# A change to a kernel

A Trainium2 kernel in raw Bass. Each change is traced through the code before it is run; then its result is given, and at the end why.

## The inputs

From the reference program:

~~~python
D_MODEL = 2048
BATCH = 1
SEQ = 512
DEPTH = 1
CONV_WIDTH = D_MODEL // 2
CONV_KERNEL = 31
N_HEADS = 8
HEAD_DIM = D_MODEL // (4 * N_HEADS)
V_DIM = 2 * HEAD_DIM
ATTN_WIDTH = N_HEADS * V_DIM
QK_WIDTH = 2 * N_HEADS * HEAD_DIM
Q_BLOCK = 128
NORM_EPS = 1e-6
SPLITS = (CONV_WIDTH, CONV_WIDTH, CONV_WIDTH, QK_WIDTH, QK_WIDTH, ATTN_WIDTH, ATTN_WIDTH, D_MODEL, D_MODEL)
IN_WIDTH = 3 * CONV_WIDTH + 2 * QK_WIDTH + 2 * ATTN_WIDTH + 2 * D_MODEL
_first_inputs = first_inputs
_narrow_inputs = first_inputs
CTX_LEN = 256
GRID_W = 64
D_MIX = D_MODEL
D_GDN = D_MIX // 2
D_RWKV = D_MIX - D_GDN
GDN_HEAD = 128
GDN_HEADS = D_GDN // GDN_HEAD
RWKV_HEAD = 64
RWKV_HEADS = D_RWKV // RWKV_HEAD
CONV_K = 5
CHUNK = 64
LORA_W = 96
LORA_A = 96
EPS = 1e-6
GN_EPS = 64e-5
GDN_COLS = 4 * D_GDN + 4 * GDN_HEADS
RWKV_SHIFT_COLS = 3 * D_RWKV + 2 * LORA_W + 2 * LORA_A
RWKV_COLS = RWKV_SHIFT_COLS + D_RWKV
IN_COLS = GDN_COLS + RWKV_COLS
_first_inputs_2 = second_inputs
def setup_inputs(seed=0):
    out = dict(first_inputs(seed))
    for name, value in second_inputs(seed + 1).items():
        if name != "x":
            out[name + "_2"] = value
    return out
def setup_inputs(seed=0):
    import zlib
    import numpy as np
    out = dict(_drawn_inputs(seed))
    spreads = {}
    factors = {'gdn_a_log_2': 2.824,
     'gdn_norm_g_2': 2.85,
     'rwkv_k_k_2': 2.701,
     'rwkv_gn_g_2': 2.968,
     'rwkv_gn_b_2': 3.024}
    for name, (base, spread) in spreads.items():
        noise = np.random.default_rng([zlib.crc32(name.encode()), seed]).standard_normal(out[name].shape)
        drawn = base * np.exp(spread * noise) if base else spread * noise
        out[name] = jnp.asarray(drawn.astype(out[name].dtype))
    for name, factor in factors.items():
        out[name] = (out[name] * factor).astype(out[name].dtype)
    return out
~~~

## The kernel

This version passes the check below. Parts that the changes do not touch are left out, as marked.

~~~python
import math
from contextlib import ExitStack
import numpy as np
import concourse.bass as bass
from concourse import mybir
F32 = mybir.dt.float32
F32R = mybir.dt.float32r
ALU = mybir.AluOpType
ACT = mybir.ActivationFunctionType
AX = mybir.AxisListType
P = 128
D = 2048
# ... lines 13 to 21 left out
CK = 31
# ... lines 23 to 28 left out
NCH = TA // C
NCC = TC // C
# ... lines 31 to 35 left out
GW = 1024
# ... lines 37 to 40 left out
SYS = NCH * (RH + GH)
BATCH = NCH * GH
class Link:
    def __init__(self, eng, sem):
        self.eng, self.sem, self.base, self.n, self.i, self.per = eng, sem, 0, 0, None, 0
    def __call__(self, ins):
        ins.then_inc(self.sem, 1)
        self.n += 1
        at = self.base + self.n
        self.eng.wait_ge(self.sem, at if self.i is None else self.i * self.per + at)
    def enter(self, i, per):
        self.base, self.n, self.i, self.per = self.base + self.n, 0, i, per
    def leave(self, times):
        assert self.n == self.per, f"the body signals {self.n} times, not {self.per}"
        self.base, self.n, self.i = self.base + times * self.per, 0, None
# ... lines 56 to 80 left out
CT = CW // P
PAD = CK - 1
TILES_HEAD = 6
# ... lines 84 to 127 left out
    link(nc.gpsimd.affine_select(out=k.ident[:], in_=k.ident[:], compare_op=ALU.not_equal, fill=1.0,
                                 base=0, pattern=[[-1, P]], channel_multiplier=1))
# ... lines 130 to 136 left out
        link(nc.gpsimd.affine_select(out=m, in_=m, compare_op=ALU.is_ge, fill=0.0, base=-strict,
                                     pattern=[[sign, C]], channel_multiplier=-sign))
# ... lines 139 to 144 left out
class Opening:
# ... lines 146 to 149 left out
    def __init__(self, nc, st, k, x, w, c, vectors, xs, hT):
# ... lines 151 to 163 left out
        names = ("c_in", "zeroed", "act_ok", "vec_in", "pick_ok", "mm", "taken", "cols", "cols_ok", "squared", "var", "root", "normed", "tr",
                 "out", "high", "low", "chain", "achain", "pchain")
# ... lines 166 to 184 left out
    def squares(self, act_e):
        link = Link(act_e, self.s["achain"])
# ... lines 187 to 209 left out
    def normalise(self, dve):
        nc, link = self.nc, Link(dve, self.s["chain"])
# ... lines 212 to 218 left out
        self.link = link
    def columns(self, dve, b):
# ... lines 221 to 224 left out
        for part in range(2):
            self.link(nc.vector.tensor_tensor(self.sc[:, part, ks], self.ps_c[:, part, ks], self.vec[:, part, ks], ALU.add))
# ... lines 227 to 245 left out
    def turn_columns(self, pe, i):
        b, part = divmod(i, 2)
        if i == 0:
            pe.wait_ge(self.s["pick_ok"], 1)
        if part == 0 and b > 0:
            pe.wait_ge(self.s["cols_ok"], b)
        pe.wait_ge(self.s["taken"], i + 1)
        for j in range(4):
            last = self.nc.tensor.matmul(self.ps_c[:, part, 4 * b + j:4 * b + j + 1], self.sums[:, i % 2, j * P:(j + 1) * P], self.pick[:],
                                         start=True, stop=True)
        last.then_inc(self.s["cols"], 1)
    def turn(self, pe, b):
        if b == 0:
            pe.wait_ge(self.k.ident_ok, 1)
        for kt in range(4 * b, 4 * b + 4):
            if b > 0:
                pe.wait_ge(self.s["out"], kt - 3)
            for t in range(TT):
                if kt == 0:
                    pe.wait_ge(self.s["normed"], t + 1)
                last = self.nc.tensor.matmul(self.ps_t[:, kt % 4, t * P:(t + 1) * P], self.xs[:, t, kt * P:(kt + 1) * P], self.k.ident[:],
                                             start=True, stop=True)
            last.then_inc(self.s["tr"], 1)
def opening(nc, k, a, proj, xs, hT):
    with Stage(nc, "open") as st:
        k.ident_ok = st.sem("ident_ok")
        m = Opening(nc, st, k, a["x"][0], a["w_ada_groups"], a["c_columns"], a["opening_vectors"], xs, hT)
        with nc.Block() as block:
# ... lines 274 to 281 left out
            def _(pool):
                m.clear(pool)
                build_constants(nc, pool, Link(pool, m.s["pchain"]), k)
            @block.tensor
            def _(pe):
                for i in range(2 * m.PAIRS):
                    for q in range(m.QUARTERS):
                        m.multiply(pe, m.QUARTERS * i + q)
                    if i % 2 == 0:
                        m.turn(pe, i // 2)
# ... lines 292 to 316 left out
class Conv:
    def __init__(self, nc, st, k, conv_w, conv_b, cn_g, cn_b, convT, room, scratch, ps):
# ... lines 319 to 324 left out
        self.sq = room
        self.cz = room
        self.mean, self.rstd = scratch
        names = ("loaded", "u_done", "gated", "sums", "mean_ok", "centred", "squared", "var", "root", "normed", "acted", "z_used", "chain")
# ... lines 329 to 335 left out
    def start(self, dve):
        self.link = Link(dve, self.s["chain"])
# ... lines 338 to 349 left out
    def taps_of(self, dve, proj, i, part):
        link, nc = self.link, self.nc
        acc, u = self.convT[:, i, :], self.up[:, i % 2]
        first, end = (1 + 5 * part if part else 0), min(CK, 6 + 5 * part)
        if part == 0:
# ... lines 355 to 357 left out
        for j in range(first, end):
# ... lines 359 to 362 left out
        if part == 5:
# ... lines 364 to 375 left out
        at = self.convT[:, 4 * half:4 * half + 4]
# ... lines 377 to 398 left out
        at = self.convT[:, 4 * half:4 * half + 4]
# ... lines 400 to 415 left out
class Attention:
    def __init__(self, nc, st, k, lams, subln_g, attnT, room):
# ... lines 418 to 425 left out
        self.sc = room[:, 0:4].rearrange("p (b m) n -> p b m n", b=2)
        self.aT = room[:, 4:8]
# ... lines 428 to 433 left out
        names = ("loaded", "dist_ok", "lam_a", "lam_v", "sc_done", "biased", "exped", "weights", "tr", "tr_out", "v_tr", "v_out",
                 "pv", "o_sq", "ms", "var", "root", "o_out", "chain", "achain", "pchain")
# ... lines 436 to 441 left out
    def distances(self, pool):
        nc, link = self.nc, Link(pool, self.s["pchain"])
# ... lines 444 to 447 left out
        link(nc.gpsimd.affine_select(out=self.dist[:], in_=self.dist[:], compare_op=ALU.is_ge, fill=-1e30, base=T - P,
                                     pattern=[[-1, 2 * T - P]], channel_multiplier=1))
        pool.sem_inc(self.s["dist_ok"], 1)
    def start_act(self, act_e):
        self.alink = Link(act_e, self.s["achain"])
# ... lines 453 to 455 left out
    def start(self, dve):
        nc, lam, lam_in = self.nc, self.lam, self.lam_in
        link = self.link = Link(dve, self.s["chain"])
# ... lines 459 to 546 left out
        nc, link, sc, stat = self.nc, self.link, self.sc, self.stat
# ... lines 548 to 558 left out
        nc, link, sc = self.nc, self.link, self.sc
# ... lines 560 to 572 left out
        nc, link = self.nc, self.link
        dve.wait_ge(self.s["root"], h + 1)
        at = self.attnT[:, h, :]
# ... lines 576 to 581 left out
class Modulator:
# ... lines 583 to 585 left out
    def __init__(self, nc, st, k, parts):
# ... lines 587 to 594 left out
        names = ("v_in", "v_ok", "v_act", "mm", "sums", "rows", "taken", "chain")
        self.s = {n: st.sem("m_" + n) for n in names}
        self.w_in, self.stored = st.sems("mw_in", 2), st.sem("mstored")
        self.blocks = [(w.rearrange("(g j p) c -> g p j c", p=P, j=self.GROUP), c, mod, rows)
                       for _, w, mod, rows, first, end in parts for c in range(first, end, self.COLS)]
# ... lines 600 to 607 left out
    def choose(self, dve):
        link = Link(dve, self.s["chain"])
# ... lines 610 to 621 left out
    def multiply(self, pe, m):
        if m == 0:
            pe.wait_ge(self.s["v_act"], 1)
        if m % 4 == 0 and m > 0:
            pe.wait_ge(self.s["rows"], m // 4)
# ... lines 627 to 639 left out
    def store(self, act_e, b):
        _, c, mod, rows = self.blocks[b]
# ... lines 642 to 644 left out
        self.nc.scalar.activation(self.row[:], self.ps[0:4, 1, :], ACT.Copy).then_inc(self.s["rows"], 1)
        act_e.wait_ge(self.s["rows"], b + 1)
        act_e.dma_start(mod[:, c:c + self.COLS], self.row[rows]).then_inc(self.stored, 16)
# ... lines 648 to 666 left out
def conv_at(n):
    i, part = divmod(n - 2, TILES_HEAD)
    return (i, part) if n >= 2 and i < CT else None
def front(nc, k, a, hT, proj, convT, attnT, p1, mod1, mod2):
    with Stage(nc, "front") as st:
        room = st.sb("room", [P, CT, T])
        proj.ps = st.ps("ps", [P, 2, BANK])
        attn = Attention(nc, st, k, (a["lam_q1"][0], a["lam_k1"][0], a["lam_q2"][0], a["lam_k2"][0]), a["subln_g"][0], attnT, room)
        conv = Conv(nc, st, k, a["conv_w"][0], a["conv_b"][0], a["cn_g"][0], a["cn_b"][0], convT, room, (attn.sq[:], attn.rstd[:]), attn.ps_m[:])
# ... lines 676 to 792 left out
class Merge:
    CT, UNITS, ROOM = CW // P, 2 * (D // P), 4
# ... lines 795 to 950 left out
class Middle:
    CT2 = TC // P
    TURN = 16
    def __init__(self, nc, st, k, w, a, mod1, mod2, x1, hT, hc, merged):
# ... lines 955 to 961 left out
        self.part = self.y[:, 2:4]
# ... lines 963 to 965 left out
        self.rows = st.sb("rows", [KT, 4, P])
# ... lines 967 to 972 left out
        names = ("gate_in", "gate_ok", "rows_in", "cols_tr", "cols_ok", "ctx_in", "c_sq", "c_var", "c_root", "c_normed", "c_tr", "c_out",
                 "c_high", "c_low", "squared", "var1", "root1", "x_in", "x1_ok", "sq2", "var2", "root2", "normed", "tr", "out", "high",
                 "low", "stored", "chain", "achain")
# ... lines 976 to 985 left out
    def load_gate(self, sp):
        first = 2 * D
        for to, row in ((self.gate[:], self.mod1[0, first:first + D]), (self.part[:, 0], self.a["b_ada"][0, first:first + D]),
                        (self.part[:, 1], self.a["g_post"][0])):
            sp.dma_start(to, row.partition_broadcast(P)).then_inc(self.s["gate_in"], 16)
    def load_rows(self, sp):
        sp.dma_start(self.vec[:], self.a["middle_vectors"]).then_inc(self.s["rows_in"], 16)
        for j in range(2):
            sp.dma_start(self.rows[:, 2 * j:2 * j + 2, :], self.mod2[j, 0:2 * D].rearrange("(s k n) -> k s n", s=2, k=KT)).then_inc(self.s["rows_in"], 16)
# ... lines 995 to 1007 left out
    def begin(self, dve):
        self.dlink = Link(dve, self.s["chain"])
    def make_gate(self, dve, part):
        if part == 0:
            dve.wait_ge(self.s["gate_in"], 48)
        self.link(self.nc.vector.tensor_tensor(self.gate[:], self.gate[:], self.part[:, part], (ALU.add, ALU.mult)[part]))
        if part == 1:
            dve.sem_inc(self.s["gate_ok"], 1)
    def turn_rows(self, pe):
        pe.wait_ge(self.s["rows_in"], 48)
        for j in range(4):
            last = self.nc.tensor.matmul(self.side[:, 0, j * KT:(j + 1) * KT], self.rows[:, j, :], self.k.ident[0:KT, 0:KT], start=True, stop=True)
# ... lines 1020 to 1029 left out
    def ctx_squares(self, act_e):
        act_e.wait_ge(self.s["ctx_in"], 16 * self.CT2)
        link = Link(act_e, self.s["achain"])
# ... lines 1033 to 1108 left out
        at = slice(t, t + 1)
# ... lines 1110 to 1112 left out
        at = slice(t, t + 1)
# ... lines 1114 to 1116 left out
        at = slice(t, t + 1)
# ... lines 1118 to 1122 left out
    def turn(self, pe):
        one = lambda kt, t: self.nc.tensor.matmul(self.turned(kt)[:, t * P:(t + 1) * P], self.x[:, t, kt * P:(kt + 1) * P], self.k.ident[:],
                                                  start=True, stop=True)
        for t in range(TT):
            pe.wait_ge(self.s["normed"], t + 1)
            for kt in range(8):
                last = one(kt, t)
                if t == TT - 1:
                    last.then_inc(self.s["tr"], 1)
        for kt in range(8, KT):
            pe.wait_ge(self.s["out"], kt - 7)
            for t in range(TT):
                last = one(kt, t)
            last.then_inc(self.s["tr"], 1)
# ... lines 1137 to 1150 left out
def middle(nc, k, a, mod1, mod2, x1, hT, hc, merged):
    with Stage(nc, "mid") as st:
# ... lines 1153 to 1155 left out
        with nc.Block() as block:
# ... lines 1157 to 1171 left out
            def _(pe):
# ... lines 1173 to 1179 left out
                m.turn(pe)
# ... lines 1181 to 1235 left out
class Closing:
    def __init__(self, nc, st, w, a, mod2, x1, out):
# ... lines 1238 to 1246 left out
        names = ("gate_in", "gain_in", "gate_ok", "z_in", "sum_ok", "squared", "weighed", "var", "root", "inv_ok", "stored", "chain")
        self.s = {n: st.sem("c_" + n) for n in names}
        self.done = st.sems("done", 2)
    def load(self, sp):
        first = 2 * D
        sp.dma_start(self.gate[:], self.mod2[0, first:first + D].partition_broadcast(P)).then_inc(self.s["gate_in"], 16)
        sp.dma_start(self.gain[:], self.a["b_ada_2"][0, first:first + D].partition_broadcast(P)).then_inc(self.s["gate_in"], 16)
# ... lines 1254 to 1287 left out
    def variance(self, dve):
        nc, link = self.nc, Link(dve, self.s["chain"])
# ... lines 1290 to 1372 left out
GATE_ROWS = 2 * 32
class Projection2:
# ... lines 1375 to 1400 left out
    def multiply(self, pe, n):
# ... lines 1402 to 1405 left out
        for h, first, end in ((self.h[0], 0, T), (self.h[1], T, TA)):
            if end > TILES2[n][3]:
                continue
            for kt in range(KT):
                for term, (x, y) in enumerate(TERMS):
                    last = self.nc.tensor.matmul(self.ps[0:width, n % 3, first:end], self.wb[:, n % 2, x, kt, 0:width],
# ... lines 1412 to 1414 left out
class DeltaGates:
    def __init__(self, nc, st, k, gT, dt_bias, a_log, room):
        self.nc, self.k, self.gT, self.sources, self.gx = nc, k, gT, (dt_bias, a_log), room
# ... lines 1418 to 1429 left out
    def start(self, dve):
        link = self.link = Link(dve, self.s["dchain"])
# ... lines 1432 to 1435 left out
    def take(self, act_e, proj):
        link = self.alink = Link(act_e, self.s["achain"])
# ... lines 1438 to 1444 left out
    def spread(self, pe, proj):
        pe.wait_ge(proj.ev, 1)
        pe.wait_ge(self.s["placed"], 1)
        for first, end in ((0, T), (T, TA)):
            last = self.nc.tensor.matmul(proj.ps[:, 0, first:end], self.place[:], self.flat[:, first:end], start=True, stop=True)
        last.then_inc(self.s["spread"], 1)
    def magnitude(self, dve, proj):
        nc, link, x, e = self.nc, self.link, self.gT[0:GATE_ROWS, :], self.gx[:, 0, :]
# ... lines 1453 to 1461 left out
    def series(self, dve, part):
        nc, link = self.nc, self.link
        x, (e, y, acc) = self.gT[0:GATE_ROWS, :], (self.gx[:, n, :] for n in range(3))
        if part == 0:
# ... lines 1466 to 1468 left out
        elif part == 1:
# ... lines 1470 to 1474 left out
        elif part == 2:
# ... lines 1476 to 1482 left out
    def add_up(self, dve, d):
        nc, link = self.nc, self.link
        RUN, RUNS = 16, C // 16
        rows = slice(32 * d, 32 * d + 32)
        v = self.gT[rows, :].rearrange("p (m n) -> p m n", n=RUN)
        at = lambda n, size: size - 1 - n if d else n
# ... lines 1489 to 1491 left out
        v = self.gT[rows, :].rearrange("p (c b n) -> p c b n", b=RUNS, n=RUN)
        before = self.gx[rows, 0, 0:NCH * RUNS].rearrange("p (c b) -> p c b", b=RUNS)
# ... lines 1494 to 1502 left out
class ShortConv:
    def __init__(self, nc, st, p2, conv_w, out):
# ... lines 1505 to 1508 left out
        self.s = {n: st.sem("cv_" + n) for n in ("loaded", "conv", "silu", "chain")}
# ... lines 1510 to 1517 left out
    def start(self, dve):
        self.link = Link(dve, self.s["chain"])
# ... lines 1520 to 1557 left out
class Shift:
    def __init__(self, nc, st, p2, mu):
# ... lines 1560 to 1563 left out
        self.s = {n: st.sem("mx_" + n) for n in ("loaded", "mixed", "chain", "tick")}
# ... lines 1565 to 1567 left out
    def start(self, pool):
        self.link = Link(pool, self.s["chain"])
# ... lines 1570 to 1585 left out
    def mix(self, pool, proj, n):
        nc, link, m, (_, col, _, w) = self.nc, self.link, MIX2.index(n), TILES2[n]
        tile, x, dx = (col - OFF_R) // P, self.x[:, m % 3], self.dx
        pool.wait_ge(proj.ev, TAKEN2[n + 1])
        for p, rows, q in self.pieces(tile):
            r = slice(p, p + rows)
            gx, gd = (y[r, 0:T].rearrange("p (a b) -> p a b", b=GRID) for y in (x, dx))
            sub = lambda to, a, b: link(nc.gpsimd.tensor_tensor(to, a, b, ALU.subtract))
            def neg(to, a):
                pool.sem_inc(self.s["tick"], 1)
# ... lines 1596 to 1616 left out
        pool.sem_inc(self.s["tick"], 1)
# ... lines 1618 to 1624 left out
class InverseNorms:
    ROWS = 2 * GH + RH
    GROUP = 4
    def __init__(self, nc, st, k, k_k, norms):
# ... lines 1629 to 1636 left out
        self.s = {n: st.sem("n_" + n) for n in ("loaded", "ready", "squared", "summed", "taken", "folded", "var", "root", "inv", "stored", "chain")}
    def load(self, sp):
        sp.dma_start(self.kk[:], self.k_k).then_inc(self.s["loaded"], 16)
    def start(self, dve):
        nc, at = self.nc, self.ROWS - 1
        link = self.link = Link(dve, self.s["chain"])
# ... lines 1643 to 1668 left out
    def add(self, pe, n):
# ... lines 1670 to 1678 left out
        for first, end, at, tiles in parts:
            for g in range(self.GROUP):
# ... lines 1681 to 1685 left out
                last = self.nc.tensor.matmul(self.ps[self.ROWS * g:self.ROWS * (g + 1), first:end], pick, self.sq[:, g, at:at + end - first],
# ... lines 1687 to 1691 left out
    def fold_groups(self, pe):
        pe.wait_ge(self.s["taken"], 1)
        for first, end in ((0, T), (T, TA)):
            last = self.nc.tensor.matmul(self.ps[0:self.ROWS, first:end], self.fold[:], self.sq[:, 0, first:end], start=True, stop=True)
# ... lines 1696 to 1727 left out
def second(nc, k, a, hT, hc, gates_scr, p2, norms, ahead):
    with Stage(nc, "in2") as st:
# ... lines 1730 to 1732 left out
        room = out[0:GATE_ROWS].rearrange("p a b -> p (a b)")[:, 0:3 * TA].rearrange("p (a b) -> p a b", b=TA)
        gates = DeltaGates(nc, st, k, gT, a["gdn_dt_bias_2"][0], a["gdn_a_log_2"][0], room)
# ... lines 1735 to 1834 left out
R_PARTS = (("home", C, R_AT + 2 * C, NCH), ("read", R_AT + 3 * C, C, T // C), ("turn", R_AT + 4 * C, 2 * C, NCH),
           ("mix", R_AT + 6 * C, 2 * C, T // C))
R_COLS = R_AT + 8 * C
class DeltaInputs:
    AT = 85120
    def __init__(self, st, p2, norms, gates_scr):
        self.p2, self.norms, self.gates_scr = p2, norms, gates_scr
        at = self.AT
# ... lines 1843 to 1847 left out
        self.g_in, self.n_in = st.sem("g_in"), st.sem("n_in")
        self.x_in, self.stored = st.sems("x_in", 3), st.sems("g_stored", 2)
    def load_common(self, sp):
        sp.dma_start(self.gT[:], self.gates_scr).then_inc(self.g_in, 16)
        sp.dma_start(self.inv[:], self.norms).then_inc(self.n_in, 16)
    def load(self, sp, i):
        for j, (x, width) in enumerate(((self.q, T), (self.k, TA), (self.v, TA))):
            rows = slice(i * P + j * GW, (i + 1) * P + j * GW)
            sp.dma_start(x[:, i % 3], self.p2[rows, 0:width]).then_inc(self.x_in[i % 3], 16)
# ... lines 1857 to 1859 left out
class DeltaPrep:
    ROWS = InverseNorms.ROWS
    def __init__(self, nc, st, k, given, g_scr, systems):
        self.nc, self.k, self.given, self.g_scr, self.systems = nc, k, given, g_scr, systems
# ... lines 1864 to 1891 left out
    def start(self, dve):
        nc, ident = self.nc, self.k.ident
        link = self.link = Link(dve, self.s["dchain"])
# ... lines 1895 to 1923 left out
    def scales(self, pe, i):
        if i == 0:
            pe.wait_ge(self.s["sel_ok"], 2)
            pe.wait_ge(self.given.n_in, 16)
# ... lines 1928 to 2006 left out
    def start_act(self, act_e):
        self.alink = Link(act_e, self.s["achain"])
# ... lines 2009 to 2026 left out
    def store(self, sp, i):
# ... lines 2028 to 2032 left out
        for d in range(2):
# ... lines 2034 to 2037 left out
            rows = self.systems[d, 0:NCH * GH, :].rearrange("(c h) (s t) -> h s c t", h=GH, t=C)
            sp.dma_start(rows[i:i + 1].rearrange("h s c t -> (h s) c t"),
                         self.nb[64 * d:64 * d + 64, u]).then_inc(self.stored[u], 16)
def delta_prep(nc, k, given, ahead, g_scr, systems):
    with Stage(nc, "gprep") as st:
        m = DeltaPrep(nc, st, k, given, g_scr, systems)
# ... lines 2044 to 2050 left out
                    if i == 4:
                        ahead.load_common(sp)
                    if i >= 5:
                        ahead.load(sp, i - 5)
            @block.tensor
            def _(pe):
                m.turn_gates(pe)
                for i in range(GH):
                    m.broadcast(pe, i, 0)
                    if i > 0:
                        m.turn_keys(pe, i - 1)
                    m.scales(pe, i)
                    m.broadcast(pe, i, 1)
                    m.products(pe, i)
                    m.turn_values(pe, i)
                m.turn_keys(pe, GH - 1)
            @block.scalar
            def _(act_e):
                m.start_act(act_e)
                for i in range(GH):
                    m.from_start(act_e, i, 0)
                    m.from_start(act_e, i, 1)
                    m.exponentials(act_e, i)
                    m.values_out(act_e, i)
            @block.vector
            def _(dve):
                m.start(dve)
                for i in range(GH):
                    m.differences(dve, i, 0)
                    if i == 0:
                        m.select(dve)
                    else:
                        m.tails(dve, i - 1)
                    m.scale_keys(dve, i)
                    m.heads(dve, i, 0)
                    m.differences(dve, i, 1)
                    m.hold(dve, i)
                    m.heads(dve, i, 1)
                    m.weights(dve, i)
                m.tails(dve, GH - 1)
HC = C // 2
BLOCK = HC * C + HC
class Solver:
    AT = 85120
    def __init__(self, st, name, room=None):
        if room is None:
            room = st.sb(f"{name}n", [BATCH, 2 * BLOCK + HC * HC // 2], at=self.AT)
        self.n, self.tmp = room[:, 0:2 * BLOCK], room[:, 2 * BLOCK:2 * BLOCK + HC * HC // 2]
        self.n_in, self.again, self.y_out, self.chain, self.tick = (
            st.sem(name + x) for x in ("n_in", "again", "y_out", "chain", "tick"))
        self.rows = self.n[:, 0:C * C]
def substitute(ops, link, m, d, steps):
    y = m.n.rearrange("p (b r) -> p b r", r=BLOCK)[:, :, 0:HC * C].rearrange("p b (i j) -> p b i j", j=C)
    if steps.start == 0:
        link(ops.memset(m.rows[:, 0:C * C:C + 1], 2.0))
    for step in steps:
        j = HC - 1 - step if d else step
        a, after = (slice(j, HC), slice(0, j)) if d else (slice(0, j + 1), slice(j + 1, HC))
        na, ni = step + 1, HC - 1 - step
        t = m.tmp[:, 0:2 * na * ni].rearrange("p (b x y) -> p b x y", b=2, y=ni)
        link(ops.tensor_tensor(t, y[:, :, a, j:j + 1].to_broadcast([BATCH, 2, na, ni]),
                               y[:, :, j:j + 1, after].to_broadcast([BATCH, 2, na, ni]), ALU.mult))
        link(ops.tensor_tensor(y[:, :, a, after], y[:, :, a, after], t, ALU.subtract))
def turn(eng, ops, link, m, d):
    eng.sem_inc(m.tick, 1)
    link(ops.memset(m.rows[:, 0:C * C:C + 1], 1.0))
    full = m.rows.rearrange("p (i j) -> p i j", j=C)
    lo, hi = slice(0, HC), slice(HC, C)
    near, far = (hi, lo) if d else (lo, hi)
    flip = lambda x: x.rearrange("p i j -> p j i")
    link(ops.tensor_copy(full[:, far, near], flip(full[:, near, far])))
    link(ops.tensor_copy(full[:, near, far], flip(full[:, near, near])))
def rows_of(systems, batch, d):
    return systems[d, batch * BATCH:(batch + 1) * BATCH, :]
SPLIT = 20
def begin(nc, pool, link, m, systems, batch, d, before):
    pool.dma_start(m.rows, rows_of(systems, batch, d)).then_inc(m.n_in, 16)
    pool.wait_ge(m.n_in, before * 16 + 16)
    substitute(nc.gpsimd, link, m, d, range(0, SPLIT))
def end(nc, pool, link, m, systems, batch, d):
    substitute(nc.gpsimd, link, m, d, range(SPLIT, HC - 1))
    turn(pool, nc.gpsimd, link, m, d)
    pool.sem_inc(m.tick, 1)
    pool.dma_start(rows_of(systems, batch, d), m.rows).then_inc(m.y_out, 16)
STEPS = [(T // C + i, NCH - 1 - i, False) for i in range(NCC)] + [(i, T // C - 1 - i, True) for i in range(T // C)]
def quarter(half, d):
    r = HC * d
    own = slice(64 * half + r, 64 * half + r + HC)
    other = slice(64 * half + HC - r, 64 * half + C - r)
    return own, other, slice(HC - r, C - r), slice(r, r + HC)
class RwkvInputs:
    AT = 179424
    def __init__(self, st, p2, norms, w_up, a_up, vectors):
        self.p2, self.norms, self.ups, self.vectors = p2, norms, (w_up, a_up), vectors
        at = self.AT
# ... lines 2146 to 2152 left out
        self.r, self.k, self.v = ([y[:, first:end] for y in x] for first, end in ((0, T), (T, T + TA), (T + TA, T + 2 * TA)))
# ... lines 2154 to 2161 left out
    def load(self, sp, i):
        u = i % 3
        rows = lambda at: slice(at + i * P, at + (i + 1) * P)
        sp.dma_start(self.r[u], self.p2[rows(OFF_R), 0:T]).then_inc(self.x_in[u], 16)
        sp.dma_start(self.k[u], self.p2[rows(OFF_R + GW), :]).then_inc(self.x_in[u], 16)
        sp.dma_start(self.v[u], self.p2[rows(OFF_R + 2 * GW), :]).then_inc(self.x_in[u], 16)
        for d in range(2):
            for j, w in enumerate(self.ups):
                sp.dma_start(self.up[:, u, j, d, :], w[d][:, rows(0)]).then_inc(self.x_in[u], 16)
# ... lines 2171 to 2177 left out
class RwkvPrep:
# ... lines 2179 to 2182 left out
    def __init__(self, nc, st, k, given, r_scr, v_scr, bonus, systems):
        self.nc, self.k, self.given, self.r_scr, self.v_scr, self.bonus_out, self.systems = nc, k, given, r_scr, v_scr, bonus, systems
# ... lines 2185 to 2195 left out
        self.obs = [st.sb(f"ob{u}", [P, NCH, R_COLS], at=Solver.AT + 18688 + u * 4 * NCH * R_COLS) for u in range(3)]
# ... lines 2197 to 2199 left out
        names = ("low_ok", "sel_ok", "x_free", "norms", "keyed", "zw", "za", "w_out", "a_out",
                 "g_ok", "exped", "ops_ok", "mb", "mk", "m_out", "tokb", "tokk", "tokv", "b_out", "k_out", "v_out",
                 "bon_ps", "bon_ok", "vchain", "achain", "tick")
# ... lines 2203 to 2212 left out
    def start(self, dve):
        nc = self.nc
        link = self.link = Link(dve, self.s["vchain"])
# ... lines 2216 to 2223 left out
    def start_act(self, act_e):
        self.alink = Link(act_e, self.s["achain"])
# ... lines 2226 to 2299 left out
    def mask(self, dve, i, d, name):
# ... lines 2301 to 2303 left out
        first = self.ob(i, d)[:, :, col:col + C]
        both = bass.AP(first.tensor, first.offset, [first.ap[0], first.ap[1], [other - col, 2], first.ap[2]])
# ... lines 2306 to 2315 left out
    def products(self, pe, sem, lhs, rhs, ps, width):
        pe.sem_inc(self.s["tick"], 1)
# ... lines 2318 to 2378 left out
    def store(self, sp, i, d):
# ... lines 2380 to 2382 left out
        for h in range(2):
            rows = self.systems[d, NCH * GH:SYS, :].rearrange("(q h c) (s t) -> (q h) s c t", c=NCH, h=2, t=C)
            sp.dma_start(rows[2 * i + h:2 * i + h + 1].rearrange("q s c t -> (q s) c t"),
# ... lines 2386 to 2400 left out
def rwkv_prep(nc, k, before, given, ahead, solver, r_scr, v_scr, bonus, systems):
    with Stage(nc, "rprep") as st:
        m = RwkvPrep(nc, st, k, given, r_scr, v_scr, bonus, systems)
        with nc.Block() as block:
            @block.gpsimd
            def _(pool):
                link = solver.link = Link(pool, solver.chain)
                before.finish(pool)
                for n, (batch, d) in enumerate(((0, 0), (0, 1), (1, 0), (1, 1))):
# ... lines 2410 to 2412 left out
                    if n > 0:
                        pool.wait_ge(solver.y_out, 16 * n)
                        pool.sem_inc(solver.tick, 1)
                    begin(nc, pool, link, solver, systems, batch, d, n)
                    if n < 3:
                        end(nc, pool, link, solver, systems, batch, d)
            @block.sync
            def _(sp):
                for i in range(RP):
# ... lines 2422 to 2425 left out
                    if i == RP - 2:
# ... lines 2427 to 2429 left out
                        sp.wait_ge(solver.y_out, 32)
# ... lines 2431 to 2510 left out
class DeltaOperands:
    AT = RwkvInputs.AT
    def __init__(self, st, g_scr, systems):
        self.g_scr, self.systems = g_scr, systems
# ... lines 2515 to 2536 left out
    def load_inverse(self, sp, k):
        for d in range(2):
            mats = self.systems[d, 0:NCH * GH, :].rearrange("(c h) (s t) -> c s h t", h=GH, t=C)
            sp.dma_start(self.inv[64 * d:64 * d + 64, k % 3], mats[STEPS[k][d]]).then_inc(self.inv_in[k % 3], 16)
class DeltaScan:
    H = GH // 2
    AT = 68736
    def __init__(self, nc, st, given, slots):
# ... lines 2545 to 2549 left out
        self.mid = st.sb("gmid", [P, GH, HC], at=given.AT + 43200)
# ... lines 2551 to 2553 left out
        self.px = self.middle_bank[:, 0:GH * HC].rearrange("p (h t) -> p h t", t=HC)
# ... lines 2555 to 2657 left out
    def start(self, dve):
        self.link = Link(dve, self.vlink)
# ... lines 2660 to 2686 left out
        nc, u, H, link, state = self.nc, k % 2, self.H, self.link, self.state
# ... lines 2688 to 2698 left out
class RwkvScan:
    A_, R_, M_AK, M_RB, M_RK, B_, K_ = (("home", R_AT + C), ("read", 0), ("home", R_AT), ("mix", 0), ("mix", C), ("turn", 0), ("turn", C))
    AT = Solver.AT + 18688
    def __init__(self, nc, st, r_scr, v_scr, systems, oT, px, po):
        self.nc, self.r_scr, self.v_scr, self.systems, self.oT = nc, r_scr, v_scr, systems, oT
# ... lines 2704 to 2707 left out
        self.inv = st.sb("rinv", [P, 3, 2, RP, C], at=Solver.AT)
        self.mid = st.sb("rmid", [P, RP, HC], at=Solver.AT + 12288)
        self.y = st.sb("ry", [P, 2, RP, RD], at=Solver.AT + 13312)
# ... lines 2711 to 2720 left out
    def load(self, sp, k):
# ... lines 2722 to 2726 left out
        home, turn = self.parts["home"], self.parts["turn"]
        at = 64 * (k // 2)
# ... lines 2729 to 2731 left out
        sp.dma_start(turn[:, u, 0], self.r_scr["turn"][c[0], 0]).then_inc(even, 16)
        sp.wait_ge(odd, at + 16)
        sp.dma_start(turn[:, u, 1], self.r_scr["turn"][c[1], 1]).then_inc(odd, 16)
# ... lines 2735 to 2740 left out
        if STEPS[k][2]:
            read, mix = self.parts["read"], self.parts["mix"]
            first, second, shown = self.shown[2 * u], self.shown[2 * u + 1], 32 * ((k - NCC) // 2)
            sp.dma_start(read[:, u, 0], self.r_scr["read"][c[0], 0]).then_inc(first, 16)
            sp.wait_ge(even, at + 64)
            sp.dma_start(read[:, u, 1], self.r_scr["read"][c[1], 1]).then_inc(first, 16)
            sp.dma_start(mix[:, u, 0], self.r_scr["mix"][c[0], 0]).then_inc(second, 16)
            sp.wait_ge(first, shown + 32)
            sp.dma_start(mix[:, u, 1], self.r_scr["mix"][c[1], 1]).then_inc(second, 16)
    def load_inverse(self, sp, k):
        if k >= 3:
            sp.wait_ge(self.s["u_ok"], 2 * (k - 2))
        for d in range(2):
            mats = self.systems[d, NCH * GH:SYS, :].rearrange("(q h c) (s t) -> c h s q t", c=NCH, h=2, t=C)
# ... lines 2755 to 2777 left out
    def term(self, bank, q, h, lhs, rhs, at, first, end):
        r, to = slice(64 * at, 64 * at + 64), slice(64 * h, 64 * h + 64)
        return self.nc.tensor.matmul(bank[to, q * C:(q + 1) * C], lhs[r, q], rhs[r, q], start=first and q == 0, stop=end and q == RP - 1)
    def part(self, k, d, at):
        name, col = at
        return self.parts[name][:, k % 2, d, :, col:col + C]
    def value_keys(self, pe, k):
# ... lines 2785 to 2789 left out
        for q in range(RP):
            for d in range(2):
                for h in range(2):
                    self.term(self.work[d], q, 1 - h if d else h, self.part(k, d, self.M_AK), self.val[:, u, d], h, True, False)
    def state_keys(self, pe, k):
# ... lines 2795 to 2798 left out
        for q in range(RP):
            for d in range(2):
                for h in range(2):
                    last = self.term(self.work[d], q, 1 - h if d else h, self.part(k, d, self.A_), self.state[:, d], h, False, True)
        last.then_inc(self.s["w_ok"], 1)
    def state_outputs(self, pe, k):
# ... lines 2805 to 2808 left out
        for q in range(RP):
            for d in range(2):
                for h in range(2):
                    last = self.term(self.po[d], q, h, self.state[:, d], self.part(k, d, self.R_), h, True, False)
# ... lines 2813 to 2822 left out
    def value_outputs(self, pe, k):
        u = k % 2
        pe.wait_ge(self.s["ro_ok"], k - NCC + 1)
        for q in range(RP):
            for d in range(2):
                for h in range(2):
                    self.term(self.po[d], q, h, self.val[:, u, 2 * d], self.part(k, d, self.M_RK), 1 - h if d else h, False, False)
    def advance(self, pe, k):
# ... lines 2831 to 2833 left out
        for n, col in enumerate((self.B_, self.K_)):
            for q in range(RP):
                for d in range(2):
                    for h in range(2):
                        rhs = self.val[:, u, 2 * d] if n else self.y[:, d]
                        last = self.term(self.work[d], q, h, self.part(k, d, col), rhs, 1 - h if d else h, n == 0, n == 1)
        last.then_inc(self.s["st_ok"], 1)
    def rest_outputs(self, pe, k):
        for q in range(RP):
            for d in range(2):
                for h in range(2):
                    last = self.term(self.po[d], q, h, self.y[:, d], self.part(k, d, self.M_RB), 1 - h if d else h, False, True)
# ... lines 2846 to 2875 left out
    def start(self, dve):
        self.link = Link(dve, self.vlink)
# ... lines 2878 to 2881 left out
        nc, u, link, state = self.nc, k % 2, self.link, self.state
# ... lines 2883 to 2912 left out
        at = g.given.AT + 44224
# ... lines 2914 to 2937 left out
        nc, link, at = self.nc, self.g.link, 2 * GH - 1
# ... lines 2939 to 2945 left out
        nc, link, ident = self.nc, self.g.link, self.k.ident
# ... lines 2947 to 2990 left out
        nc, link, y = self.nc, self.g.link, self.yT[:, t]
# ... lines 2992 to 3011 left out
    def square(self, act_e, t):
        act_e.wait_ge(self.s["centred"], t + 1)
        if t < 2:
            act_e.wait_ge(self.s["summed"], self.G_TILES)
        else:
            act_e.wait_ge(self.s["r_summed"], t - 1)
        self.nc.scalar.activation(self.sq[:, t % 2], self.r.oT[:, t], ACT.Square).then_inc(self.s["r_squared"], 1)
    def add_pair(self, pe, t):
        pe.wait_ge(self.s["r_squared"], t + 1)
        at = RH - 2 - 2 * t
        self.nc.tensor.matmul(self.r.po[0][0:RH, :], self.two[:, at:at + RH], self.sq[:, t % 2],
                              start=t == 0, stop=t == self.R_TILES - 1).then_inc(self.s["r_summed"], 1)
    def r_variance(self, dve):
        dve.wait_ge(self.s["r_summed"], self.R_TILES)
        self.g.link(self.nc.vector.tensor_scalar(self.inv[1], self.r.po[0][0:RH, :], 1.0 / RD, GN_EPS, ALU.mult, ALU.add))
        dve.sem_inc(self.s["r_var"], 1)
    def r_root(self, act_e):
        act_e.wait_ge(self.s["r_var"], 1)
        self.nc.scalar.activation(self.inv[1], self.inv[1], ACT.Sqrt).then_inc(self.s["r_root"], 1)
    def r_invert(self, dve):
        dve.wait_ge(self.s["r_root"], 1)
        self.g.link(self.nc.vector.reciprocal(self.inv[1], self.inv[1]))
        dve.sem_inc(self.s["r_inv"], 1)
    def r_spread(self, pe, t):
        if t == 0:
            pe.wait_ge(self.s["r_inv"], 1)
        if t >= 2:
            pe.wait_ge(self.s["r_normed"], t - 1)
        self.nc.tensor.matmul(self.g.work[t % 2][:], self.sel[1][:, t], self.inv[1], start=True, stop=True).then_inc(self.s["r_spread"], 1)
    def r_output(self, dve, t):
        nc, link, o = self.nc, self.g.link, self.r.oT[:, t]
        if t == 0:
            dve.wait_ge(self.s["bo_in"], 16)
            dve.wait_ge(self.s["zr_in"], 16)
        dve.wait_ge(self.s["r_spread"], t + 1)
        link(nc.vector.scalar_tensor_tensor(o, o, self.vec[:, 0, t:t + 1], self.g.work[t % 2][:], ALU.mult, ALU.mult))
        dve.sem_inc(self.s["r_normed"], 1)
        link(nc.vector.scalar_tensor_tensor(o, o, self.vec[:, 1, t:t + 1], self.bo[:, t], ALU.add, ALU.add))
        link(nc.vector.tensor_tensor(o, o, self.zr[:, t], ALU.mult))
LAG = 8
def scans(nc, k, p2, gain, vectors, bonus, before, given, first, r_scr, v_scr, systems, slots, late, yT):
    with Stage(nc, "scan") as st:
        g = DeltaScan(nc, st, given, slots)
        r_px = g.middle_bank[:, GH * HC:GH * HC + RP * HC].rearrange("p (q t) -> p q t", t=HC)
# ... lines 3056 to 3061 stand in the diff
            @block.sync
            def _(sp):
                g.load(sp, 1)
                before.finish(sp)
                sp.dma_start(second.rows, rows_of(systems, 2, 0)).then_inc(second.n_in, 16)
                before.finish_small(sp)
                for n in range(NCH + LAG):
                    if in_g(n + 2):
                        g.load(sp, n + 2)
                    if in_g(n + 3):
                        g.load_inverse(sp, n + 3)
                    if in_r(n) and in_r(n + 2):
                        r.load(sp, n + 2 - LAG)
                    if in_r(n) and in_r(n + 3):
                        r.load_inverse(sp, n + 3 - LAG)
                    if n == LAG - 3:
# ... lines 3078 to 3084 stand in the diff
                    if n == 2:
                        out.load_vectors(sp)
                    if n == NCH:
                        out.load(sp, "zg")
                out.load(sp, "bonus")
                out.load(sp, "zr")
            @block.tensor
            def _(pe):
                g.middle(pe, 0)
                g.offdiagonal(pe, 0)
                for n in range(NCH + LAG):
                    if in_g(n):
                        g.keys(pe, n)
                    if in_r(n):
                        r.state_keys(pe, n - LAG)
                        if STEPS[n - LAG][2]:
                            if n == NCH:
                                pe.wait_ge(g.s["o_out"], 4 * (T // C))
                            r.state_outputs(pe, n - LAG)
                    if in_g(n + 1):
                        if in_r(n):
                            pe.wait_ge(r.s["inv_ok"], 4 * (n - LAG) + 4)
                        g.middle(pe, n + 1)
                    if in_r(n + 1):
                        r.middle(pe, n + 1 - LAG)
                    if in_g(n):
                        if STEPS[n][2]:
                            g.state_outputs(pe, n, 0)
                        g.values(pe, n)
                    if in_r(n):
                        r.values(pe, n - LAG)
                    if in_g(n + 1):
                        if in_r(n + 1):
                            pe.wait_ge(r.s["mid_ok"], n + 2 - LAG)
                        g.offdiagonal(pe, n + 1)
                    if in_r(n + 1):
                        r.offdiagonal(pe, n + 1 - LAG)
                    if in_r(n) and STEPS[n - LAG][2]:
                        r.value_outputs(pe, n - LAG)
                    if in_g(n):
                        g.advance(pe, n, 0)
                    if in_r(n):
                        r.advance(pe, n - LAG)
                    if in_g(n):
                        g.advance(pe, n, 1)
                    if in_r(n) and STEPS[n - LAG][2]:
                        r.rest_outputs(pe, n - LAG)
                    if n >= NCH:
                        out.fold(pe, n - NCH)
                    if n > NCH:
                        out.add(pe, n - NCH - 1)
                    if in_r(n + 1):
                        r.value_keys(pe, n + 1 - LAG)
                out.add(pe, GH - 1)
                for t in range(GH + 2):
                    if t < GH:
                        out.mean(pe, t)
                    if t >= 2:
                        out.add_pair(pe, t - 2)
                        out.spread(pe, t - 2)
                for t in range(GH):
                    out.r_spread(pe, t)
            @block.scalar
            def _(act_e):
                g.to_middle(act_e, 0)
                g.complete(act_e, 0)
                for n in range(NCH + LAG):
                    if in_r(n):
                        r.negate(act_e, n - LAG)
                    if in_g(n + 1):
                        if in_r(n + 1):
                            act_e.wait_ge(r.s["mid_ps"], n + 2 - LAG)
                        g.to_middle(act_e, n + 1)
                    if in_r(n + 1):
                        r.to_middle(act_e, n + 1 - LAG)
                    if in_r(n):
                        r.take_values(act_e, n - LAG)
                    if in_g(n + 1):
                        if in_r(n + 1):
                            act_e.wait_ge(r.s["off_ps"], n + 2 - LAG)
                        g.complete(act_e, n + 1)
                    if in_r(n + 1):
                        r.complete(act_e, n + 1 - LAG)
                    if n == NCC:
                        before.finish_small(act_e)
                    if in_g(n) and STEPS[n][2]:
                        g.store(act_e, n)
                    if n >= NCH:
                        out.take(act_e, n - NCH)
                out.root(act_e)
                for t in range(GH):
                    out.square(act_e, t)
                out.r_root(act_e)
# ... lines 3178 to 3192 stand in the diff
                        g.update(dve, n, 0)
                    if in_r(n):
# ... lines 3195 to 3200 stand in the diff
                        r.start(dve)
                        out.start(dve)
                    if n == NCH - 1:
                        out.select(dve)
                out.finished(dve)
                out.variance(dve)
                out.invert(dve)
                for t in range(GH + 1):
                    if t < GH:
                        out.centre(dve, t)
                    if t >= 1:
                        out.output(dve, t - 1)
                out.r_variance(dve)
                out.r_invert(dve)
                for t in range(GH):
                    out.r_output(dve, t)
            @block.gpsimd
            def _(pool):
                first.link.eng = pool
                end(nc, pool, first.link, first, systems, 1, 1)
                link = Link(pool, second.chain)
# ... lines 3222 to 3237 stand in the diff
    pass
def program(nc, a, out):
    dram = lambda name, shape: nc.dram_tensor(name, shape, F32).ap()
    mod1 = dram("mod1", (1, 3 * D))
    mod2 = dram("mod2", (2, 3 * D))
    p1 = dram("p1", (IN1, T))
    x1 = dram("x1", (T, D))
    p2 = dram("p2", (OFF_R + SHIFT + GW, TA))
    g_scr = {name: dram(f"g_{name}", shape) for name, shape in G_PARTS.items()}
    r_scr = {name: dram(f"r_{name}", (n, 2, P, RP, width)) for name, _, width, n in R_PARTS}
    v_scr = dram("v_scr", (NCH, P, RP, C))
    norms = dram("norms", (InverseNorms.ROWS, TA))
    bonus = dram("bonus", (GW, T))
    gates_scr = dram("gates_scr", (P, TA))
    merged = dram("merged", (D, T))
    systems = dram("systems", (2, SYS, C * C))
    with Stage(nc, "all") as st:
        k = Constants()
        k.ident, k.ones, k.bd64 = (st.sb(n, [P, P]) for n in ("ident", "ones", "bd64"))
        k.mask = st.sb("mask", [P, 2, 2, C])
        k.gmask = st.sb("gmask", [P, 2, C])
        pre = st
        given_g = DeltaInputs(pre, p2, norms, gates_scr)
        given_r = RwkvInputs(pre, p2, norms, a["rwkv_w_up_2"][0], a["rwkv_a_up_2"][0], a["rwkv_vectors"])
        given_s = DeltaOperands(pre, g_scr, systems)
        solver = Solver(pre, "s")
        with Stage(nc, "b") as s1:
            hT = s1.sb("hT", [P, 2, KT, T], F32R)
            with Stage(nc, "bf") as s2:
                both = s2.sb("both", [P, KT, T])
                convT, attnT = both[:, 0:CT], both[:, CT:KT]
                with Stage(nc, "p1") as s3:
                    proj = Projection(nc, s3, hT, a["w_in_tiles"])
                    opening(nc, k, a, proj, both[:].rearrange("p (t j) n -> p t (j n)", t=TT), hT)
                    front(nc, k, a, hT, proj, convT, attnT, p1, mod1, mod2)
                merge(nc, p1, convT, attnT, a["w_branch_units"], hT[:], merged)
            hc = s1.sb("hc", [P, 2, KT, TC], F32R)
            middle(nc, k, a, mod1, mod2, x1, hT, hc, merged)
            second(nc, k, a, hT, hc, gates_scr, p2, norms, given_g)
        delta_prep(nc, k, given_g, given_r, g_scr, systems)
        rwkv_prep(nc, k, given_g, given_r, given_s, solver, r_scr, v_scr, bonus, systems)
        with Stage(nc, "b2y") as s1:
            y2T = s1.sb("y2T", [P, KT, T])
            gT = y2T[:, 0:GH]
            with Stage(nc, "b2o") as s2:
                late = s2.sb("late", [P, T // C // 2, GW])
                slots = [gT[:, 2 * c:2 * c + 2, :].rearrange("p a n -> p (a n)") for c in range(T // C // 2)] + [late[:, c] for c in range(T // C // 2)]
                scans(nc, k, p2, a["gdn_norm_g_2"][0].unsqueeze(1), a["rwkv_out_vectors"], bonus, given_r, given_s, solver, r_scr, v_scr, systems, slots, late, y2T)
# ... lines 3286 to 3290 left out
def kernel(**inputs):
# ... lines 3292 to 3304 left out
    tile = lambda w, first, width, k0=0, k=KT: np.swapaxes(np.reshape(w[k0 * P:(k0 + k) * P, first:first + width], (k, P, width)), 0, 1)
# ... lines 3306 to 3309 left out
    inputs["w_ada_groups"] = np.stack([tile(ada, part * D + b * BANK, BANK, q * Opening.GROUP, Opening.GROUP)
                                       for b in range(Opening.PAIRS) for part in range(2) for q in range(Opening.QUARTERS)])
    inputs["w_branch_units"] = np.stack([tile(inputs[w][0], b * P, P, 0, CW // P) for b in range(D // P) for w in ("w_conv_out", "w_attn_out")])
    for to, w in (("w_o_parts", "w_o"), ("w_out_parts", "w_out_2")):
# ... lines 3314 to 3328 left out
~~~

## The check

Each version is built for the chip and then run in the instruction-level simulator with its race detector on. The run must end, and the outputs must be finite and agree with the reference within bounds. A version can fail by a data race, a semaphore race, a deadlock, NaN or inf, wrong values, a read of memory that it has not written, or a refusal by the build. The simulator fills memory that was never written with NaN and refuses most reads of bytes that still belong to an earlier tile.

## Change 1, to the kernel above

~~~diff
--- before.py
+++ after.py
@@ -3056,6 +3056,7 @@
         r = RwkvScan(nc, st, r_scr, v_scr, systems, yT[:, GH:2 * GH], r_px, g.po)
         out = HeadOutputs(nc, st, k, p2, gain, vectors, bonus, g, r, late, yT)
         second = Solver(st, "sp", r.ops[0:BATCH, 1])
+        third = Solver(st, "sd")
         in_g = lambda n: 0 <= n < NCH
         in_r = lambda n: LAG <= n < NCH + LAG
         with nc.Block() as block:
@@ -3078,7 +3079,7 @@
                         r.load(sp, 0)
                     if n == LAG - 2:
                         sp.wait_ge(second.y_out, 16)
-                        sp.wait_ge(first.y_out, 80)
+                        sp.wait_ge(third.y_out, 16)
                         for m in range(3):
                             r.load_inverse(sp, m)
                         r.load(sp, 1)
@@ -3178,15 +3179,27 @@
             @block.vector
             def _(dve):
                 g.start(dve)
+                link = Link(dve, third.chain)
+                def solve(n, part):
+                    if 2 <= n < LAG - 1:
+                        if n == 2 and part == 0:
+                            dve.wait_ge(third.n_in, 16)
+                        at = 6 * (n - 2) + 2 * part
+                        substitute(nc.vector, link, third, 1, range(at, at + 2 if at + 3 < HC - 1 else HC - 1))
+                        if n == LAG - 2 and part == 2:
+                            turn(dve, nc.vector, link, third, 1)
+                            dve.sem_inc(third.again, 1)
                 for n in range(NCH + LAG):
                     if in_g(n):
                         g.remainders(dve, n)
+                        solve(n, 0)
                     if in_r(n):
                         r.negate_other(dve, n - LAG)
                     if in_g(n):
                         if in_g(n + 1):
                             g.clear(dve, n + 1)
                         g.weigh(dve, n)
+                        solve(n, 1)
                     if in_r(n):
                         r.take_other(dve, n - LAG)
                     if in_g(n):
@@ -3195,6 +3208,7 @@
                         r.update(dve, n - LAG)
                     if in_g(n):
                         g.update(dve, n, 1)
+                        solve(n, 2)
                     if in_r(n):
                         r.collect(dve, n - LAG)
                     if n == 0:
@@ -3222,16 +3236,13 @@
                 pool.wait_ge(second.n_in, 16)
                 substitute(nc.gpsimd, link, second, 0, range(0, 8))
                 pool.wait_ge(first.y_out, 64)
-                pool.dma_start(first.rows, rows_of(systems, 2, 1)).then_inc(first.again, 16)
+                pool.dma_start(first.rows, rows_of(systems, 2, 1)).then_inc(third.n_in, 16)
                 substitute(nc.gpsimd, link, second, 0, range(8, HC - 1))
                 turn(pool, nc.gpsimd, link, second, 0)
                 pool.sem_inc(second.tick, 1)
                 pool.dma_start(rows_of(systems, 2, 0), second.rows).then_inc(second.y_out, 16)
-                pool.wait_ge(first.again, 16)
-                substitute(nc.gpsimd, first.link, first, 1, range(0, HC - 1))
-                turn(pool, nc.gpsimd, first.link, first, 1)
-                pool.sem_inc(first.tick, 1)
-                pool.dma_start(rows_of(systems, 2, 1), first.rows).then_inc(first.y_out, 16)
+                pool.wait_ge(third.again, 1)
+                pool.dma_start(rows_of(systems, 2, 1), third.rows).then_inc(third.y_out, 16)
                 for n in range(NCH):
                     r.clear(pool, n)
 class Constants:
~~~

### Trace

1. The diff, hunk by hunk.
- Hunk 1: adds `third = Solver(st, "sd")`. With `room is None` it allocates `st.sb("sdn", [BATCH, 2 * BLOCK + HC * HC // 2], at=self.AT)` and five new semaphores.
- Hunk 2: SP at `n == LAG - 2` waits `third.y_out >= 16` instead of `first.y_out >= 80`.
- Hunks 3 and 4: DVE gets a `Link` on `third.chain` and `solve(n, part)`, which runs `substitute` and `turn` on `third` for d = 1 and ends with `third.again += 1`.
- Hunk 5: Pool still loads into `first.rows` but signals `third.n_in`. Its own solve of batch 2, d = 1 is removed. It waits `third.again >= 1` and stores `third.rows` with `third.y_out`.

2. Addresses. `first` is `solver = Solver(pre, "s")`, also with `room=None`, so it sits at `AT = 85120` under the name `sn`. `third` sits at the same 85120 with the same shape under the name `sdn`. With C = 64, HC = 32 and BLOCK = 32·64 + 32 = 2080. The room is 4160 + 512 = 4672 fp32, or 18688 bytes, which agrees with `RwkvScan.AT = Solver.AT + 18688`. No space is added. The two tensors are the same bytes under two names. The body of `Stage.sb` is left out. The passing code already places `rinv` at `Solver.AT` over `sn`, which shows overlapping placement builds; it says nothing about reading through an alias.

3. Who writes `sdn` before its first read? The load is `pool.dma_start(first.rows, rows_of(systems, 2, 1)).then_inc(third.n_in, 16)`. Its destination is `first.rows`, columns 0:4096 of `sn`, not `third.rows`. No printed line loads into `sdn`.
DVE at n = 2, part 0 waits `third.n_in >= 16` and calls `substitute(..., range(0, 2))`. Since `steps.start == 0`, it first runs `memset(m.rows[:, 0:C * C:C + 1], 2.0)`. That writes the 64 diagonal elements, columns 0, 65, …, 4095, under `sdn`.
Step 0 with d = 1: j = 31, `a = slice(31, 32)`, `after = slice(0, 31)`, na = 1, ni = 31.
- First input `y[:, :, 31:32, 31:32]`: for b = 0 column 31·64 + 31 = 2015 = 31·65; for b = 1 column 2080 + 2015 = 4095 = 63·65. Both are diagonal and were just written under `sdn`.
- Second input `y[:, :, 31:32, 0:31]`: for b = 0 columns 1984 to 2014; for b = 1 columns 4064 to 4094. The nearest multiples of 65 are 1950, 2015, 4030 and 4095, so none of these is diagonal.
Those 62 elements per partition were last written by the DMA into `sn`, and nothing wrote them under `sdn`. The physical values are the right ones, but the simulator refuses most reads of bytes that still belong to an earlier tile. The first `tensor_tensor` of the solve is such a read, on every schedule.

4. Is that read at least ordered? The load is issued after `pool.wait_ge(first.y_out, 64)`. The count: three `end` calls in `rwkv_prep` give 48, and `end(nc, pool, first.link, first, systems, 1, 1)` gives 64. So the store out of `sn` has completed before the overwrite. `third.n_in` is fresh, has one DMA on it, and DVE waits for the full 16. The Trainium skill, DMA: Bandwidth & Descriptors, states that only the full count means all data has landed; 16 is that count. The fault of step 3 is therefore about ownership of the bytes, not timing.

5. Coverage of the steps. `at = 6 * (n - 2) + 2 * part`, for n = 2 to 6.
- n = 2: at = 0, 2, 4, ranges 0–1, 2–3, 4–5.
- n = 4: at = 12, 14, 16, ranges 12–13, 14–15, 16–17.
- n = 6: at = 24 gives 24–25; at = 26 has 29 < 31, giving 26–27; at = 28 has 31 < 31 false, so `range(28, 31)`.
Steps 0 to 30 run once each, as `range(0, HC - 1)` did. The memset fires only at at = 0. `solve` sits under `in_g(n)`; NCH is 768/64 = 12, so n = 2 to 6 all qualify. The largest scratch is 2·16·16 = 512 elements at step 15, equal to `tmp`.

6. Legality and neighbours on DVE. All operands are fp32 SBUF starting at partition 0, with BATCH = 12·8 = 96 partitions, so both inputs start in one quadrant. Each instruction is followed by a wait on `third.chain`, so the same-engine reads after writes are closed. In `turn` with d = 1, near = hi and far = lo: the first copy reads `full[32:64, 0:32]` and writes `full[0:32, 32:64]`; the second reads `full[32:64, 32:64]` and writes `full[32:64, 0:32]`. Source and destination are disjoint in both. `dve.sem_inc(third.again, 1)` follows the link wait of the last copy, so it marks completion.

7. Waits that went with the removed block. `first.again >= 16` is replaced by DVE's `third.n_in >= 16`. `first.y_out >= 80` is replaced by `third.y_out >= 16`, incremented by the one store. SP then runs `r.load_inverse`, which writes `rinv` at 85120 and reads `systems`; the chain is DVE solve, `third.again`, Pool store, `third.y_out`, SP load, so both the SBUF overwrite and the DRAM read are ordered. `third.again` has one increment and one wait. `r.clear(pool, n)` still follows the store's issue; its waits are left out.

8. Could the new dependency close a cycle? SP blocks in trip 6 until DVE finishes `solve(6, 2)`. Before blocking, SP has issued `g.load` up to 8 and `g.load_inverse` up to 9, since those lines precede the `n == LAG - 2` branch. DVE's trip 6 needs g data of steps 6 and 7 at most. On PE, `in_r(n + 1)` first holds at n = 7, so no r work stands in front of g work of trip 6. DVE at n = 2 needs Pool's load, which needs `second.n_in` and `first.y_out >= 64`; SP issues the `second.rows` load before its loop, and the store comes from Pool itself. `r.load(sp, 0)` at trip 5 may wait on Pool's `second` work; its waits are left out, and that Pool work needs nothing from DVE in the printed lines. No cycle appears.

9. Weighing. Counts, step ranges, operands and semaphores all close. One fault remains, and it is certain on every schedule: the load lands under `first.rows` while DVE reads the off-diagonal elements through `third`, a different tensor at the same address that only received its diagonal. It is met at n = 2, part 0, step 0, before any other changed work on DVE. If the simulator tracked these raw tensors by address alone, the version would compute the right result; the stated rule about bytes of an earlier tile points the other way. The forecast is a refused read of memory that still belongs to `sn`.

Verdict before the run: it reads memory that it has not written, or goes out of bounds (chance of passing: 22 in 100).

### Result

The version read memory that it had not written, or went out of bounds.

~~~text
RuntimeError: Attempt to read data for sbuf tensor scan_sdn_25253 (id: 143) accessed memory that's potentially conflicting with
  - all_sn_66 (line 68, 
~~~

## Trying a fix

Step 3 found this fault: `scan_sdn_25253` (id 143) is `third`, read by DVE, and `all_sn_66` is `first`, under whose name the load wrote. `line 68` belongs to the `all_sn_66` entry, where the message is cut. The load must write `third.rows`.

~~~diff
--- before.py
+++ after.py
@@ -3237,5 +3237,5 @@
                 substitute(nc.gpsimd, link, second, 0, range(0, 8))
                 pool.wait_ge(first.y_out, 64)
-                pool.dma_start(first.rows, rows_of(systems, 2, 1)).then_inc(third.n_in, 16)
+                pool.dma_start(third.rows, rows_of(systems, 2, 1)).then_inc(third.n_in, 16)
                 substitute(nc.gpsimd, link, second, 0, range(8, HC - 1))
                 turn(pool, nc.gpsimd, link, second, 0)
~~~

All 4096 columns that the solve and the store read are now written under `third`, and `tmp` is written before each read. The wait for `first.y_out` at 64 still orders the last store out of `sn` before the load, and DVE still waits for 16 on `third.n_in`. No count or space total changes. What remains is a second fault hidden behind the first, such as an overlap or a wait in left-out lines. Chance of passing: 82 in 100.

The patched version passed the check.

The run confirms that with the load under `third` the check finds nothing else in the whole program, which was not run on a chip. By the printed code the patch only quiets the check: `first.rows` and `third.rows` name the same bytes, and every wait stays. It gives up no overlap and no part of the change. "The load must write `third.rows`" is too strong: load, solve and store all through the tensor of `first` would also agree in name.

## Why change 1 failed

The deciding rule comes from the check and its message: most reads of bytes that still belong to another tensor are refused, and this `tensor_tensor` read is one of them. In the kernel before the change the same load into `first.rows` was read back through `first`, under one name.

By the code only the checker objects: both tensors have `at=self.AT` and one shape, and DVE waits for the full 16. On a chip: not run.

The trace in hindsight. Step 3 decided it. Its columns, the count of 64 in step 4, the ranges of step 5 and the 18688 bytes recount correctly. Step 9 is false in "before any other changed work on DVE": the wait on `third.n_in` and the diagonal memset come first. The message settles step 9's doubt: ownership is tracked by tensor, not by address alone. Steps 2, 5 and 6 rest on values of C, TA and GH, and on `Stage.sb`, whose lines are left out; steps 7 and 8 left waits in `r.clear` and `r.load` open, and the patched version keeps those lines and passes.

To carry over. When a change allocates a new tensor at the fixed address of an existing one, check under which name each byte is last written before the first read through the new name; a load into the old name does not count for the checker, even when the semaphores order it.
